# A change to a kernel

A Trainium2 kernel in Tile. Each change is traced through the code before it is run; then its result is given, and at the end why.

## The inputs

From the reference program:

~~~python
D_MODEL = 1024
BATCH = 1
SEQ = 256
DEPTH = 2
M_HEADS = 4
M_HEAD_DIM = 256
M_WIDTH = M_HEADS * M_HEAD_DIM
M_CHUNK = 128
CONV_WIDTH = 5
ATT_SLOTS = 8
ATT_HEAD_DIM = 64
ATT_PATTERNS = ((128, 1), (512, 4), (2048, 16))
N_PATTERNS = 3
ATT_HEADS = ATT_SLOTS * N_PATTERNS
ATT_WIDTH = ATT_HEADS * ATT_HEAD_DIM
ATT_OUT = ATT_SLOTS * ATT_HEAD_DIM
D_FF = -(-8 * D_MODEL // (3 * 256)) * 256
DN_ALPHA = (2 * DEPTH) ** 0.25
DN_BETA = (8 * DEPTH) ** -0.25
LN_EPS = 1e-5
NEG = -1e30
IN_SECTIONS = (2 * M_WIDTH, M_WIDTH, M_WIDTH, 4 * M_HEADS, 3 * ATT_WIDTH, 2 * D_MODEL)
N_IN = sum(IN_SECTIONS)
SSM_HEAD_DIM = 64
SSM_HEADS = D_MODEL // SSM_HEAD_DIM
SSM_WIDTH = SSM_HEADS * SSM_HEAD_DIM
SSM_GROUPS = 2
SSM_STATE = 128
SSM_CONV = 7
SSM_CHUNK = 128
ATTN_HEAD_DIM = 64
ATTN_HEADS = D_MODEL // ATTN_HEAD_DIM
ATTN_KV_HEADS = ATTN_HEADS // 4
ATTN_WIDTH = ATTN_HEADS * ATTN_HEAD_DIM
KV_WIDTH = ATTN_KV_HEADS * ATTN_HEAD_DIM
WINDOW = 128
ATTN_BLOCK = 128
def setup_inputs(seed=0):
    out = dict(first_inputs(seed))
    for name, value in second_inputs(seed + 1).items():
        if name != "x":
            out[name + "_2"] = value
    return out
def setup_inputs(seed=0):
    import zlib
    import numpy as np
    out = dict(_drawn_inputs(seed))
    spreads = {}
    factors = {'conv_w': 3.649,
     'conv_b': 64.0,
     'gn_w': 32.603,
     'b_ada': 3.549,
     'conv_b_2': 3.745,
     'attn_sink_2': 8.0,
     'ffn_conv_b_2': 8.0}
    for name, (base, spread) in spreads.items():
        noise = np.random.default_rng([zlib.crc32(name.encode()), seed]).standard_normal(out[name].shape)
        drawn = base * np.exp(spread * noise) if base else spread * noise
        out[name] = __import__('jax').numpy.asarray(drawn.astype(out[name].dtype))
    for name, factor in factors.items():
        out[name] = (out[name] * factor).astype(out[name].dtype)
    return out
~~~

## The kernel

This version passes the check below. Parts that the changes do not touch are left out, as marked.

~~~python
# ... lines 1 to 4 stand in the diff
from concourse import mybir
from concourse._compat import with_exitstack
F32 = mybir.dt.float32
F32R = mybir.dt.float32r
AF = mybir.ActivationFunctionType
ALU = mybir.AluOpType
AX = mybir.AxisListType
P = 128
T = 256
D = 1024
# ... lines 15 to 18 left out
LN_EPS = 1e-5
# ... lines 20 to 25 left out
C_ID, C_TU, C_TL, C_MK = 0, 128, 256, 384
# ... lines 27 to 34 left out
EARLY = [("m_o", 0, 0), ("m_v", 0, 0), ("m_o", 0, 1), ("m_v", 0, 1), ("a_v", 0, 0)]
def mixer1_chunks(l):
    out = []
    if l == 0:
        out += [d + (0,) for d in EARLY] + [d + (1,) for d in EARLY[:3]]
    for hp in range(2):
        if l == 0:
            out += [("m_v", l, 1, 1)] * hp
        else:
            out += [(nm, l, hp, kh) for nm in ("m_o", "m_v") for kh in range(2)]
        for h in (2 * hp, 2 * hp + 1):
            for kh, nm in enumerate(("m_q", "m_k")):
                out += [(nm, l, h)] + [("a_v", l, h, kh)] * (h < 3 and (l, h, kh) != (0, 0, 0))
# ... lines 48 to 52 left out
    out += [("w_o", l, hf, kh) for hf in range(2) for kh in range(2)]
    return out
def ffn1_chunks(l):
    out = [("w13p", l, kh) for kh in range(2)] + [("w13", l, f) for f in range(2, NF)]
    out += [("w2", l, c) for c in range(11)]
    return out
def mixer2_chunks(l):
    out = [("zp", l, kh) for kh in range(2)]
# ... lines 61 to 65 left out
def ffn2_chunks(l):
    out = [("upp", l, kh) for kh in range(2)] + [("up", l, f) for f in range(2, NF)]
# ... lines 68 to 71 left out
def spread(main, extra, first, last):
    out = list(main[:first])
    n, m, done = last - first, len(extra), 0
    for i in range(first, last):
        out.append(main[i])
        while done < m * (i + 1 - first) // n:
            out.append(extra[done])
            done += 1
    return out + list(main[last:])
def make_plan():
    first = [("ada", 0, SEC[n], q) for q in range(4) for n in ("sc1", "sh1")]
    plan = []
    for l in range(DEPTH):
        m1 = spread(mixer1_chunks(l), ada_chunks(l, ["g1", "sc2", "sh2"]), 20, 46)
        plan += m1 if l else (first[:2] + m1[:2] + first[2:4] + m1[2:3] + first[4:6] + m1[3:5] +
                                 first[6:] + m1[5:])
        nxt = ada_chunks(l + 1, ["sc1", "sh1"]) if l + 1 < DEPTH else []
        plan += spread(ffn1_chunks(l), ada_chunks(l, ["g2"]) + nxt, 2, 26)
    for l in range(DEPTH):
        plan += mixer2_chunks(l) + ffn2_chunks(l)
    return plan
APART = [("w13p", l, kh) for l in range(DEPTH) for kh in range(2)] + [("upp", l, 0) for l in range(DEPTH)]
# ... lines 94 to 100 left out
def host_arrays(inp):
    w = {k: np.ascontiguousarray(v) for k, v in inp.items()}
    plan = make_plan()
    ws = np.empty((len(plan), P, 2048), np.float32)
# ... lines 105 to 117 left out
    for i, d in enumerate(plan):
# ... lines 119 to 181 left out
        ws[i] = o
# ... lines 183 to 201 left out
    perm = np.concatenate([r(0, T, 2), r(1, T, 2)])
    bt = np.empty((8, P, 2, 512), np.float32)
    for tt in range(2):
        qi = perm[tt * P:(tt + 1) * P]
        for g, (win, dil) in enumerate(PATTERNS):
            kj = perm if g == 0 else qi
# ... lines 208 to 222 left out
    res = {
        "x": w["x"].reshape(2, P, D).transpose(1, 0, 2), "c": w["c"].reshape(8, P).T, "crow": w["c"].reshape(1, D), "ws": ws, "pv1": pv1, "pv2": pv2,
# ... lines 225 to 229 left out
def two_blocks_kernel(ctx: ExitStack, tc: tile.TileContext, a: dict, out: bass.AP, stop=None):
    nc = tc.nc
    V, S, G, PE = nc.vector, nc.scalar, nc.gpsimd, nc.tensor
    plan = make_plan()
    cp = ctx.enter_context(tc.tile_pool(name="const", bufs=1))
# ... lines 235 to 243 left out
    def tmp(shape, name, dt=F32, bufs=None, parts=P):
        tp, shared = cur["tp"], cur["shared"]
        size = 4 * int(np.prod(shape))
        if size > 256:
            size = next(z for z in shared if z >= size)
            return tp.tile([parts] + list(shape), dt, tag=f"s{size}", name=name, bufs=shared[size])
        return tp.tile([parts] + list(shape), dt, tag=f"t{size}", name=name, bufs={128: 4, 256: 9}.get(size, 8))
    def bank(name):
        return sm.tile([P, 512], F32, tag="sm", name=name)
    def lbank(name):
        return lin.tile([P, 512], F32, tag="lin", name=name)
    cst = cp.tile([P, N_CST], F32, name="cst")
    x = cp.tile([P, 2, D], F32, name="xres")
    for tt in range(2):
        nc.sync.dma_start(x[:, tt], a["x"][:, tt])
    crow = tmp([D], "crow")
    trow = tmp([D], "trow")
    c1 = tmp([D], "crow1", parts=1)
    S.dma_start(c1, a["crow"])
    S.dma_start(cst[:, :P], a["cst"][:, :P])
    ident = cst[:, C_ID:C_ID + P]
# ... lines 265 to 271 left out
    halves_ = tmp([P], "halves", parts=1)
    V.memset(halves_, 0.5)
# ... lines 274 to 277 left out
    for l in range(DEPTH):
        pv1.append(cp.tile([P, a["pv1"].shape[2]], F32, name=f"pv1_{l}"))
        pv2.append(cp.tile([P, a["pv2"].shape[2]], F32, name=f"pv2_{l}"))
        rw2.append(cp.tile([P, 80], F32, name=f"rw2_{l}"))
    S.dma_start(pv1[0], a["pv1"][0])
    def late_params():
        nc.sync.dma_start(cst[:, P:], a["cst"][:, P:])
        nc.sync.dma_start(cact, a["c"])
        tc0 = cp.tile([P, 8], F32, name="tc0")
        S.activation(tc0, cact, AF.Tanh, scale=0.5)
        V.scalar_tensor_tensor(tc0, tc0, 1.0, cact, ALU.add, ALU.mult)
        V.tensor_scalar(cact, tc0, 0.5, None, ALU.mult)
        nc.sync.dma_start(pv1[1], a["pv1"][1])
        for l in range(DEPTH):
            nc.sync.dma_start(pv2[l], a["pv2"][l])
            nc.sync.dma_start(rw2[l], a["rows2"][l:l + 1, :].to_broadcast([P, 80]))
    def rowbc(l, off, n, tag, bufs):
# ... lines 295 to 306 stand in the diff
    skew = dp.tile([P, 16 * 512], F32, tag="skew", name="skew", bufs=1)
    def rel_table():
        oh = tmp([512], "oh", parts=33)
        rb = tmp([16], "relb", parts=33)
        G.dma_start(oh, a["onehot"])
        G.dma_start(rb, a["relb"])
        ps = bank("rel")
        PE.matmul(ps[0:16, :], rb, oh, start=True, stop=True)
        rt = tmp([512], "rt", parts=16)
# ... lines 316 to 319 left out
    st = {"emitted": 0, "used": 0, "cap": len(plan)}
# ... lines 321 to 323 left out
    def ada_step(d, raw):
        _, l, sec, q = d
        if sec not in (2, 5):
            if q == 0:
                ada[l, sec] = tmp([8], f"adap{sec}", bufs=1)
            for i in range(2):
                ct = 2 * q + i
                src = raw[:, i * D:(i + 1) * D]
                V.tensor_tensor_reduce(src, src, crow, 1.0, pv1[l][:, 136 + sec * 8 + ct:137 + sec * 8 + ct], ALU.mult,
                                       ALU.add, ada[l, sec][:, ct:ct + 1])
# ... lines 334 to 337 left out
        for i in range(2):
            kt = 2 * q + i
            src = raw[:, i * D:(i + 1) * D]
            if kt == 0:
                V.tensor_scalar(acc, src, cact[:, 0:1], None, ALU.mult)
            else:
                V.scalar_tensor_tensor(acc, src, cact[:, kt:kt + 1], acc, ALU.mult, ALU.add)
        if q < 3:
            return
        gt = tmp([D], "grow", bufs=2)
        G.dma_start(gt, a["rows1"][l:l + 1, sec * D:(sec + 1) * D].to_broadcast([P, D]))
        ada[l, sec] = gt
        def spread_rows():
            for hf in range(2):
                ps = bank("adag")
                PE.matmul(ps, ones, acc[:, hf * 512:(hf + 1) * 512], start=True, stop=True)
# ... lines 354 to 360 stand in the diff
            if e[0] == 0:
# ... lines 362 to 368 stand in the diff
        halves = []
        apart = d in APART
        if apart:
            his, los = (big(nm, F32R, (P, 2, 1024)) for nm in ("hib", "lob"))
        for j in range(2):
            src = raw[:, j * 1024:(j + 1) * 1024]
            if apart:
                hi, lo = his[:, j], los[:, j]
# ... lines 377 to 384 stand in the diff
        while st["emitted"] < min(n, st["cap"]):
            emit_load(st["emitted"])
            st["emitted"] += 1
    def cap_at(d):
        st["cap"] = plan.index(d)
    deferred = []
    def defer(n, fn):
        deferred.append([n, fn])
    def tick():
        for e in deferred:
            e[0] -= 1
        while True:
            e = next((e for e in deferred if e[0] <= 0), None)
            if e is None:
# ... lines 399 to 404 left out
    def chunk(*d):
        i = st["used"]
        while plan[i][0] == "ada":
            i += 1
        assert plan[i] == d, (plan[i], d)
        st["used"] = i + 1
        ahead, j = 0, i + 1
        while ahead < LOOKAHEAD and j < len(plan):
            ahead += plan[j][0] != "ada"
            j += 1
        ensure(j)
        return ready.pop(i)
    def mm3(outp, sh, sl, mh, ml, first, last):
        PE.matmul(outp, sh, mh, start=first, stop=False)
        PE.matmul(outp, sh, ml, start=False, stop=False)
        PE.matmul(outp, sl, mh, start=False, stop=last)
    def half_views(half, n):
        return tuple(t_.rearrange("p (k n) -> p k n", n=n) for t_ in half)
    def lin_st(w, u, nk=8):
# ... lines 424 to 426 left out
        for half in w:
            hi, lo = half_views(half, 1024 // nk)
            for c in range(8 // nk):
                if o % 2 == 0:
                    banks.append(lbank("lst"))
                ob = banks[-1][:, (o % 2) * T:(o % 2) * T + T]
                o += 1
                for kt in range(nk):
                    mm3(ob, hi[:, kt, c * P:(c + 1) * P], lo[:, kt, c * P:(c + 1) * P], uh[:, kt, :], ul[:, kt, :],
                        kt == 0, kt == nk - 1)
        return banks
    def mv_part(k, half, tt, u, outs, perm=False, first=0, last=7):
        hi, lo = half_views(half, 512)
        for i in range(2):
            kt = k + i
            sl = []
            for t_ in u:
                v = t_[:, kt, :]
                sl.append(v.rearrange("p (i r) -> p r i", r=2)[:, tt, :] if perm else v[:, tt * P:(tt + 1) * P])
            PE.matmul(outs[tt], sl[0], hi[:, i, :], start=kt == first, stop=False)
            PE.matmul(outs[tt], sl[0], lo[:, i, :], start=False, stop=False)
            PE.matmul(outs[tt], sl[1], hi[:, i, :], start=False, stop=kt == last)
    def lin_mv(ws, u, outs, perm=False):
        run = lambda k, half, tt: mv_part(k, half, tt, u, outs, perm)
        parts = [(k0 + 2 * j, half) for k0, w in ws for j, half in enumerate(w)]
        if len(ws) > 1:
            for tt in range(2):
                for k, half in parts:
                    run(k, half, tt)
        else:
# ... lines 457 to 472 stand in the diff
            ev = tmp([512], "ltv")
            S.activation(ev, outs[tt], AF.Copy)
            for c in range(4):
                PE.transpose(res[c // 2][:, (c % 2) * T + tt * P:(c % 2) * T + (tt + 1) * P], ev[:, c * P:(c + 1) * P],
                             ident)
        return res
    def unit(us, half, tt, act, outs, first, last):
        hi, lo = half_views(half, 512)
        for i, (kt, hf) in enumerate(us):
# ... lines 482 to 485 left out
            PE.matmul(o, sh, lo[:, i, :], start=False, stop=False)
            PE.matmul(o, sl, hi[:, i, :], start=False, stop=kt == last)
    def lin_units(w, us, act, outs, first, last):
        for j, half in enumerate(w):
            for tt in range(2):
                unit(us[2 * j:2 * j + 2], half, tt, act, outs, first, last)
# ... lines 492 to 494 left out
    def pinned():
        traced = nc.cur_bb.bb.instructions
        n0 = len(traced)
        yield
        prev = {}
        for i in traced[n0:]:
            e = i.engine
            if e in engines:
                if e in prev:
                    tc.add_manual_dep(i, prev[e].name, mybir.DependencyInfo(
                        mybir.DependencyClass.NoSync, mybir.DependencyReason.DATA), reason="pinned")
                prev[e] = i
        pins.clear()
        pins.update(prev)
    def load_next():
        st["cap"] = st["emitted"] + 1
        ensure(st["cap"])
    def cross(tail, norm, first):
        ws, act, outs, k0, k1, res, hfs = tail
        parts = [(us[2 * j:2 * j + 2], half) for w, us in ws for j, half in enumerate(w)]
        ln, tr = norm
        u = new_u() if tr else None
        vouts = []
        def head(tt):
            vouts.append(lbank("ltt"))
            for i, half in enumerate(first_w):
                mv_part(2 * i, half, tt, u, vouts)
        with pinned():
            for us, half in parts:
                unit(us, half, 0, act, outs, k0, k1)
# ... lines 525 to 527 left out
            for us, half in parts[:4]:
                unit(us, half, 1, act, outs, k0, k1)
# ... lines 530 to 533 left out
            if tr:
                tr(0, u)
            for us, half in parts[4:]:
                unit(us, half, 1, act, outs, k0, k1)
            if first:
                load_next()
                first_w = [half for d in first for half in chunk(*d)]
            res(hfs[-1], 1)
            ln(1)
            if first:
                head(0)
                tr(1, u)
                head(1)
        st["cap"] = len(plan)
        if first:
            j, k = st["emitted"], 0
            while k < LOOKAHEAD:
                k += plan[j][0] != "ada"
                j += 1
            with tc.issue_after(pins[V.engine]), tc.issue_after(pins[S.engine]):
                ensure(j)
        return u, vouts
    def transpose_to(src, dst, scale, bias, tt):
        tk = slice(tt * P, (tt + 1) * P)
        for g in range(2):
            ps = bank("tr")
            uf = tmp([4, P], "uf")
            for i in range(4):
                ct = 4 * g + i
                PE.transpose(ps[:, i * P:(i + 1) * P], src[:, ct * P:(ct + 1) * P], ident)
            for i in range(4):
                ct = 4 * g + i
                sc, pc = scale[:, ct:ct + 1], ps[:, i * P:(i + 1) * P]
                if bias is None:
                    S.activation(uf[:, i, :], pc, AF.Copy, scale=sc)
                else:
                    S.activation(uf[:, i, :], pc, AF.Identity, scale=sc, bias=bias[:, ct:ct + 1])
            hi, lo = (t_[:, 4 * g:4 * g + 4, tk] for t_ in dst)
            S.activation(hi, uf, AF.Copy)
            V.tensor_tensor(lo, uf, hi.bitcast(F32), ALU.subtract)
# ... lines 574 to 577 left out
    def norm_stats(tt, hf, stats):
        V.bn_stats(stats[:, tt, hf, :], x[:, tt, hf * 512:(hf + 1) * 512])
    def layer_norm(stats, tt, gr=None, br=None):
        mv = tmp([2], "lnmv")
        rs = tmp([1], "lnrs")
        V.bn_aggr(mv, stats[:, tt, :, :].rearrange("p a b -> p (a b)"))
        V.tensor_scalar(rs, mv[:, 1:2], LN_EPS, None, ALU.add)
        powm(rs, rs, 1)
        if gr is None:
            return V.tensor_scalar(x[:, tt, :], x[:, tt, :], mv[:, 0:1], rs, ALU.subtract, ALU.mult)
        else:
            V.scalar_tensor_tensor(x[:, tt, :], x[:, tt, :], mv[:, 0:1], gr, ALU.subtract, ALU.mult)
            for c in (slice(0, 512), slice(512, D)):
                V.scalar_tensor_tensor(x[:, tt, c], x[:, tt, c], rs, br[:, c], ALU.mult, ALU.add)
    def affine(l, which):
        gr = rowbc(l, 6 * D + which * 2 * D, D, "gb", 1)
        for tt in range(2):
            G.tensor_tensor(out=x[:, tt, :], in0=x[:, tt, :], in1=gr, op=ALU.mult)
        br = rowbc(l, 6 * D + which * 2 * D + D, D, "gb", 1)
        for tt in range(2):
            G.tensor_tensor(out=x[:, tt, :], in0=x[:, tt, :], in1=br, op=ALU.add)
    def u_coef(l, half, gb):
        sh, sc = ada[l, 3 * half], ada[l, 3 * half + 1]
        s1 = tmp([8], "us1")
        V.tensor_scalar(s1, sc, 1.0, None, ALU.add)
        if gb is None:
            return s1, sh
        g_, b_ = gb
        b1 = tmp([8], "ub1")
        V.tensor_tensor(b1, b_, s1, ALU.mult)
        V.tensor_tensor(b1, b1, sh, ALU.add)
        s2 = tmp([8], "us2")
        V.tensor_tensor(s2, g_, s1, ALU.mult)
# ... lines 611 to 629 stand in the diff
            V.tensor_scalar(s1, sc[:, c], 1.0, None, ALU.add)
# ... lines 631 to 639 stand in the diff
        y2 = tmp([n], tag + "y2")
        p = tmp([n], tag + "p")
        V.scalar_tensor_tensor(e, xin, -1.0, xin, ALU.mult, ALU.max)
        S.activation(e, e, AF.Exp, scale=-1.0)
        V.tensor_scalar(y, e, 2.0, None, ALU.add)
        V.reciprocal(y, y)
        V.tensor_tensor(y, y, e, ALU.mult)
        V.tensor_tensor(y2, y, y, ALU.mult)
        V.tensor_scalar(p, y2, 2.0 / 17, None, ALU.mult)
# ... lines 649 to 652 left out
    def small_weights(src, n, tag):
        raw = tmp([8 * n], tag + "r", bufs=1)
        hi = tmp([8 * n], tag + "h", F32R, bufs=1)
        lo = tmp([8 * n], tag + "l", F32R, bufs=1)
        nc.sync.dma_start(raw, src)
        S.activation(hi, raw, AF.Copy)
        V.tensor_tensor(lo, raw, hi.bitcast(F32), ALU.subtract)
        return hi.rearrange("p (k n) -> p k n", k=8), lo.rearrange("p (k n) -> p k n", k=8)
    def small_lin(w, u, n):
        hi, lo = w
        zt = bank("smz")
        for kt in range(8):
            mm3(zt[0:n, :T], hi[:, kt, :], lo[:, kt, :], u[0][:, kt, :], u[1][:, kt, :], kt == 0, kt == 7)
        zs_ = tmp([T], "smzs", parts=n)
        V.tensor_copy(zs_, zt[0:n, :T])
        ps = bank("smt")
        for tt in range(2):
            PE.transpose(ps[:, tt * n:(tt + 1) * n], zs_[:, tt * P:(tt + 1) * P], ident[0:n, 0:n])
        return ps
    def conv_silu(ps, nt, cw, cb, ntap, ct0, dst):
        acc = tmp([nt, T], "cacc")
        xin = tmp([nt, T], "cin")
        S.activation(xin, ps.rearrange("p (c t) -> p c t", c=nt), AF.Copy)
        m = ntap // 2
        for c in range(nt):
            src = xin[:, c, :]
            k0 = (ct0 + c) * ntap
            S.activation(acc[:, c, :], src, AF.Identity, scale=cw[:, k0 + m:k0 + m + 1],
                         bias=cb[:, ct0 + c:ct0 + c + 1])
            for j in range(ntap):
                if j == m:
                    continue
                s = j - m
                lo, hi = max(0, -s), min(T, T - s)
                V.scalar_tensor_tensor(acc[:, c, lo:hi], src[:, lo + s:hi + s], cw[:, k0 + j:k0 + j + 1],
                                       acc[:, c, lo:hi], ALU.mult, ALU.add)
# ... lines 689 to 695 stand in the diff
        V.tensor_scalar(gnh, gnw, 0.5, None, ALU.mult)
        z = tmp([2, 16], "zgs")
        z4 = z.rearrange("p t n -> p (t n)").rearrange("p (e x h) -> p e x h", x=2, h=4)
        ls = tmp([16], "ls")
        def gates_a():
            wgt = small_weights(a["wg"][l], 16, "wg")
            bg = rowbc(l, 10 * D, 16, "bg", 1)
            zp = small_lin(wgt, u, 16)
            V.tensor_tensor(z, zp[:, 0:32].rearrange("p (t n) -> p t n", t=2),
# ... lines 705 to 709 left out
            V.scalar_tensor_tensor(ls, ff, 0.0, lp, ALU.min, ALU.subtract)
# ... lines 711 to 715 left out
        def gates_b():
            cu = bank("cum")
# ... lines 718 to 723 left out
            V.tensor_tensor(gg.rearrange("p (e h) -> p e h", h=4), z4[:, :, 0, :],
                            bcum.rearrange("p (e h) -> p e h", h=4), ALU.subtract)
        def gates_c():
            tr = bank("gtr")
            for tt in range(2):
                PE.transpose(tr[0:8, tt * P:(tt + 1) * P], gg[:, tt * 8:tt * 8 + 8], ident)
            gr = tmp([T], "gr8", parts=8)
            V.tensor_copy(gr, tr[0:8, :T])
# ... lines 732 to 738 left out
        def att_values(g, kh):
            if kh == 0 and (l or g):
                avb[:] = [lbank("avl"), lbank("avl")]
            vb = avb
            v = vt[:, g] if g < 2 else vt2
            if l == 0 and g == 0:
                if kh:
                    lin_half(1, chunk("a_v", l, g, 1), u, v, perm=True)
                    va.append(v)
                tick()
                return
            lin_mv([(4 * kh, chunk("a_v", l, g, kh))], u, vb, perm=True)
            tick()
            if kh == 0:
                return
            for tt in range(2):
                S.activation(v[:, tt, :], vb[tt], AF.Copy)
            va.append(v)
# ... lines 757 to 759 left out
        def head(h, qT, kT, v):
            hc = (h % 2) * 256
            s = {}
            def scores():
                sp = bank("ms")
# ... lines 765 to 772 left out
                for d in range(2):
                    for tt in range(2):
                        if d == 0:
                            lo, hi, m0 = (0, 128, 128) if tt == 0 else (0, 256, 0)
                        else:
                            lo, hi, m0 = (0, 256, 256) if tt == 0 else (128, 256, 256)
                        rngs.append((d, tt, lo, hi, m0, 2 * tt + d))
                for d, tt, lo, hi, m0, e in rngs:
                    V.tensor_tensor_reduce(E[:, d, tt, lo:hi], grow[:, d * 4 + h, lo:hi], mk[:, m0:m0 + hi - lo],
                                           -1.0, -2 * NEG, ALU.add, ALU.min, gn[:, e:e + 1])
                for d, tt, lo, hi, m0, e in rngs:
                    S.activation(E[:, d, tt, lo:hi], E[:, d, tt, lo:hi], AF.Exp, scale=-1.0, bias=gn[:, e:e + 1])
                for d, tt, lo, hi, m0, e in rngs:
                    V.tensor_tensor_reduce(E[:, d, tt, lo:hi], E[:, d, tt, lo:hi], sp[:, tt * T + lo:tt * T + hi],
                                           1.0 / 64, 0.0, ALU.mult, ALU.add, den[:, e:e + 1])
                fl = tmp([4], "fl")
                V.tensor_tensor(fl, gn, b4[:, :, h], ALU.subtract)
# ... lines 790 to 800 left out
            def trans():
                tr = bank("mpt")
                for tt in range(2):
                    for c in range(2):
                        PE.transpose(tr[:, c * T + tt * P:c * T + (tt + 1) * P], s["p"][:, tt, c * P:(c + 1) * P],
                                     ident)
                pt = tmp([2, T], "mPT")
                S.activation(pt, tr.rearrange("p (c t) -> p c t", c=2), AF.Copy)
                s["pt"] = pt
            def pv_():
                o = bank("mo")
# ... lines 812 to 816 left out
                mv = tmp([2, 2], "hmv")
                rs = tmp([2], "hrs")
                for tt in range(2):
                    V.bn_stats(stt[:, tt, :], o[:, tt * T:(tt + 1) * T])
                    V.bn_aggr(mv[:, tt, :], stt[:, tt, :])
                V.tensor_scalar(rs, mv[:, :, 1], LN_EPS, None, ALU.add)
                powm(rs, rs, 2)
                hg = tmp([2, T], "hg")
                for tt in range(2):
                    V.tensor_scalar(hg[:, tt, :], o[:, tt * T:(tt + 1) * T], mv[:, tt, 0:1], rs[:, tt:tt + 1],
                                    ALU.subtract, ALU.mult)
                V.scalar_tensor_tensor(hg, oth[:, :, h * 256:(h + 1) * 256], 1.0, hg, ALU.add, ALU.mult)
                s["hg"] = hg
            def fin():
                tr = bank("mht")
                for c in range(2):
                    for tt in range(2):
                        PE.transpose(tr[:, c * T + tt * P:c * T + (tt + 1) * P], s["hg"][:, tt, c * P:(c + 1) * P],
                                     ident)
                for c in range(2):
                    ct = 2 * h + c
                    S.activation(ya[0][:, ct, :], tr[:, c * T:(c + 1) * T], AF.Copy, scale=gnh[:, ct:ct + 1])
                    V.scalar_tensor_tensor(ya[1][:, ct, :], tr[:, c * T:(c + 1) * T], gnh[:, ct:ct + 1],
                                           ya[0][:, ct, :].bitcast(F32), ALU.mult, ALU.subtract)
            for i, fn in enumerate((scores, trans, pv_, fin)):
                defer(1 + i, fn)
        for hp in range(2):
            def o_tail(hp, ob):
                for tt in range(2):
                    S.activation(oth[:, tt, hp * 512:(hp + 1) * 512], ob[tt], AF.Tanh, scale=0.5)
# ... lines 847 to 862 stand in the diff
                        if i != 1:
                            o_tail(i // 2, [dst[i][:, tt, :] for tt in range(2)])
                    gates_a()
                else:
                    tick()
                    tick()
                    lin_half(1, chunk("m_v", 0, 1, 1), u, vs[1])
                    tick()
                v = vs[hp]
            else:
                ob = ob0
                if hp:
                    ob = [lbank("mol"), lbank("mol")]
                    lin_mv([(4 * kh, chunk("m_o", l, hp, kh)) for kh in range(2)], u, ob)
# ... lines 877 to 882 left out
                vb = [lbank("mvl"), lbank("mvl")]
                for kh in range(2):
                    lin_mv([(4 * kh, chunk("m_v", l, hp, kh))], u, vb)
                    tick()
                v = tmp([2, 512], "mv")
                for tt in range(2):
                    S.activation(v[:, tt, :], vb[tt], AF.Copy)
            for h in (2 * hp, 2 * hp + 1):
                qk = []
                for i, nm in enumerate(("m_q", "m_k")):
                    ps, = lin_st(chunk(nm, l, h), u)
                    t_ = tmp([2, T], nm, bufs=2)
                    conv_silu(ps, 2, conv_w, conv_b, 5, 8 * i + 2 * h, t_)
                    qk.append(t_)
# ... lines 897 to 902 left out
        def slots(j, qk):
# ... lines 904 to 907 left out
            def score(i):
                def run():
                    h0 = 64 * i
                    for tt in range(2):
# ... lines 912 to 914 left out
                        sp = bank("as")
# ... lines 916 to 927 left out
            def trans():
                V.reciprocal(r, sums)
                for i in range(2):
                    for b in range(2):
                        tr = bank("apt")
                        for k in range(2):
                            for tt in range(2):
                                PE.transpose(tr[:, k * T + tt * P:k * T + (tt + 1) * P],
                                             s[i, tt][:, (2 * b + k) * P:(2 * b + k + 1) * P], ident)
                        pt = tmp([2, T], "aPT", bufs=4)
                        src = tr.rearrange("p (k t) -> p k t", k=2)
                        if b:
                            S.activation(pt, src, AF.Copy)
                        else:
                            V.tensor_copy(pt, src)
                        s["t", i, b] = pt
            def pv_():
                o = bank("ao")
# ... lines 946 to 951 left out
                for tt in range(2):
                    for i in range(2):
                        e = 2 * tt + i
                        PE.matmul(o[64 * i:64 * i + 64, T + tt * P:T + (tt + 1) * P],
                                  r[:, e:e + 1].to_broadcast([P, 64]), ident, start=True, stop=True)
                rb = tmp([T], "arb")
                S.activation(rb, o[:, T:], AF.Copy)
                os_ = tmp([T], "aos")
                V.tensor_tensor(os_, o[:, :T], rb, ALU.mult)
                src = os_.rearrange("p (r i) -> p r i", r=2)
                dh = yb[0][:, j, :].rearrange("p (i r) -> p r i", r=2)
                dl = yb[1][:, j, :].rearrange("p (i r) -> p r i", r=2)
                S.activation(dh, src, AF.Copy)
                V.tensor_tensor(dl, src, dh.bitcast(F32), ALU.subtract)
            for n_, fn in ((1, score(0)), (2, score(1)), (3, trans), (4, pv_)):
                defer(n_, fn)
        for j in range(4):
            qk = [tmp([2, T], "aqk") for _ in range(3)]
            for g in range(3):
                ps, = lin_st(chunk("a_qk", l, j, g), u)
                src = ps.rearrange("p (c i r) -> p c r i", c=2, r=2)
                dst = qk[g].rearrange("p c (r i) -> p c r i", r=2)
                S.activation(dst[:, 0], src[:, 0], AF.Copy, scale=0.125)
                V.tensor_copy(dst[:, 1], src[:, 1])
# ... lines 976 to 978 left out
        for c in range(8):
            if c % 4 == 0:
                gab.append(big("gab", shape=(P, 4, 2, T)))
            ps, = lin_st(chunk("gab", l, c), u)
            S.activation(gab[c // 4][:, c % 4].rearrange("p x t -> p (x t)"), ps, AF.Tanh, scale=0.5)
            tick()
        flush()
        for c in range(2):
            for i, ps in enumerate(lin_st(chunk("w_b", l, c), yb, nk=4)):
# ... lines 988 to 990 left out
        for c in range(4):
            ps, = lin_st(chunk("w_a", l, c), ya)
# ... lines 993 to 997 left out
            S.activation(mh, ga, AF.Copy)
            V.tensor_tensor(ml, ga, mh.bitcast(F32), ALU.subtract)
        stats = tmp([2, 2, 6], "lnst")
        gr = ada[l, 2]
        yo = {(hf, tt): lbank("wo") for hf in range(2) for tt in range(2)}
        act = lambda kt: tuple(t_[:, kt, :] for t_ in m)
        cs = [(hf, kh) for hf in range(2) for kh in range(2)]
        part = lambda hf, kh: (chunk("w_o", l, hf, kh), [(4 * kh + i, hf) for i in range(4)])
        lin_units(*part(*cs[0]), act, yo, 0, 7)
        cap_at(("w13p", l, 0))
        ws = [part(*c) for c in cs[1:]]
        return stats, (ws, act, yo, 0, 7, lambda hf, tt: residual(yo[hf, tt], hf, tt, gr, stats), (0, 1))
    def residual(yo, hf, tt, gr, stats):
        c = slice(hf * 512, (hf + 1) * 512)
# ... lines 1012 to 1014 left out
        norm_stats(tt, hf, stats)
    def ff_tiles():
        hs = [big("ffh", F32R) for _ in range(3)]
        ls_ = [big("ffl", F32R) for _ in range(3)]
        return lambda kt: (hs[kt // 8][:, kt % 8, :], ls_[kt // 8][:, kt % 8, :])
    def ffn_in(kind, l, u, outs, tail, mid=None):
        for f, ps in enumerate(turned(outs)):
            tail(f, ps)
        for f in range(2, NF):
            tail(f, lin_st(chunk(kind, l, f), u)[0])
            if mid and f == 10:
                mid()
    def ffn_out(kind, l, act, res, nxt):
        outs = {(hf, tt): lbank("ffo") for hf in range(2) for tt in range(2)}
        for c in range(8):
            lin_units(chunk(kind, l, c), w2_units(c), act, outs, 0, NF - 1)
# ... lines 1031 to 1036 left out
        ws = [(chunk(kind, l, c), w2_units(c)) for c in (8, 9, 10)]
        return ws, act, outs, 0, NF - 1, lambda hf, tt: res(outs[hf, tt], hf, tt), (1,)
    def ffn1(l, u, outs):
        act = ff_tiles()
        def tail(f, ps):
            th = tmp([T], "fth")
            S.activation(th, ps[:, :T], AF.Tanh, scale=0.5)
            V.scalar_tensor_tensor(th, th, 1.0, ps[:, :T], ALU.add, ALU.mult)
            gt = tmp([T], "fgt")
            V.tensor_tensor(gt, th, ps[:, T:], ALU.mult)
            fh, fl = act(f)
            S.activation(fh, gt, AF.Copy)
            V.tensor_tensor(fl, gt, fh.bitcast(F32), ALU.subtract)
        ffn_in("w13", l, u, outs, tail, rel_table if l == DEPTH - 1 else None)
# ... lines 1051 to 1066 stand in the diff
            stats, tail = mixer1(l, u, outs)
        u, outs = cross(tail, ln_norm(stats, u_coef(l, 1, (pv[:, 104:112], pv[:, 112:120]))),
                        [("w13p", l, kh) for kh in range(2)])
        affine(l, 0)
        stats, tail = ffn1(l, u, outs)
        gb = (pv[:, 120:128], pv[:, 128:136])
    def rms_sum(tt, hf, ss):
        j = tmp([512], "rsq")
        S.activation(j, x[:, tt, hf * 512:(hf + 1) * 512], AF.Square, accum_out=ss[:, tt, hf:hf + 1])
    def rms_rstd(ss, tt):
        rs = tmp([1], "rrs")
        V.tensor_tensor(rs, ss[:, tt, 0:1], ss[:, tt, 1:2], ALU.add)
        V.tensor_scalar(rs, rs, 1.0 / D, RMS_EPS, ALU.mult, ALU.add)
        powm(rs, rs, 1)
        return rs
    def rms_norm(ss, w, before=None):
        xn = {}
        def ln(tt):
            if before:
                before(tt)
            rs = rms_rstd(ss, tt)
            xn[tt] = tmp([D], "xn")
            V.tensor_scalar(xn[tt], x[:, tt, :], rs, None, ALU.mult)
# ... lines 1090 to 1093 left out
    def last_ln(tt):
        layer_norm(stats, tt, gr, br)
        for hf in range(2):
            rms_sum(tt, hf, ss)
    zp = lambda l: [("zp", l, kh) for kh in range(2)]
    u, outs = cross(tail, rms_norm(ss, pv2[0][:, 0:8], last_ln), zp(0))
# ... lines 1100 to 1102 left out
    def mixer2(l, u, zouts):
# ... lines 1104 to 1130 left out
        def acum():
            cu = bank("acu")
# ... lines 1133 to 1140 left out
        def arows():
            tr = bank("atr")
            for tt in range(2):
                PE.transpose(tr[0:32, tt * P:(tt + 1) * P], ac[:, tt, :], ident)
            ar = tmp([T], "ar32", parts=32)
            V.tensor_copy(ar, tr[0:32, :T])
# ... lines 1147 to 1153 left out
        def cb_prep(g):
            def run():
                ps = bank("cb")
# ... lines 1157 to 1160 left out
                def masked(dst, src, tri):
                    V.scalar_tensor_tensor(dst, src, 0.25, tri, ALU.mult, ALU.mult)
                for d, tri in ((0, triU), (1, triL)):
                    masked(t_[:, d, 0:128], ps[:, 0:128], tri)
                    S.activation(t_[:, d, 128:256], ps[:, 128 * (d + 1):128 * (d + 2)], AF.Copy, scale=0.25)
# ... lines 1166 to 1168 left out
        def xs_trans(i, xt):
            def run():
                tr = bank("xst")
                for tt in range(2):
                    for c in range(2):
                        PE.transpose(tr[:, tt * T + c * P:tt * T + (c + 1) * P], xt[:, c, tt * P:(tt + 1) * P], ident)
                xq = tmp([2, 256], "xq")
                S.activation(xq, tr.rearrange("p (t c) -> p t c", t=2), AF.Copy, scale=0.5)
# ... lines 1177 to 1188 left out
        def ssd_quarter(i, xt):
            s = {}
            def mats(h):
                def run():
# ... lines 1193 to 1201 left out
                    for d in range(2):
                        col = slice(16 * d + h, 16 * d + h + 1)
# ... lines 1204 to 1212 left out
            def prod(pr):
                def run():
                    if pr == 0:
                        s["y"] = bank("sy")
# ... lines 1217 to 1223 left out
                    ct = 2 * i + pr
                    V.scalar_tensor_tensor(ysb[:, ct, :], xt[:, pr, :], dsk[:, ct:ct + 1], o, ALU.mult, ALU.add)
# ... lines 1226 to 1228 left out
        def group_norm(g):
            def run():
                ss = bank("gss")
                js = []
                for c in (4 * g, 4 * g + 2):
# ... lines 1234 to 1237 left out
                    js.append(j)
# ... lines 1239 to 1244 left out
                powm(rt, rt, 2)
                rs = bank("grs")[:, :T]
                for tt in range(2):
                    PE.matmul(rs[:, tt * P:(tt + 1) * P], rt[:, tt:tt + 1].to_broadcast([P, P]), ident, start=True,
                              stop=True)
                for c in (4 * g, 4 * g + 2):
                    for k in range(2):
                        V.scalar_tensor_tensor(ysb[:, c + k, :], ysb[:, c + k, :], snh[:, c + k:c + k + 1], rs,
                                               ALU.mult, ALU.mult)
                    hi, lo = (t_[:, c:c + 2, :] for t_ in mixs)
                    S.activation(hi, ysb[:, c:c + 2, :], AF.Copy)
                    V.tensor_tensor(lo, ysb[:, c:c + 2, :], hi.bitcast(F32), ALU.subtract)
# ... lines 1257 to 1260 left out
        def attn(c):
            s = {}
            wts = {}
            def load(i):
                def run():
                    wts[i] = tmp([2, 384], "wtab")
                    src = bass.AP(tensor=skew.tensor, offset=skew.offset + (4 * c + 2 * i) * 512 + 127,
                                  ap=[[16 * 512 - 1, P], [512, 2], [1, 384]])
                    nc.sync.dma_start(wts[i], src)
# ... lines 1270 to 1274 left out
            def score(i):
                def run():
# ... lines 1277 to 1279 left out
                    sp = bank("qs")
# ... lines 1281 to 1293 left out
            def trans(i):
                def run():
                    tr = bank("qtr")
                    for tt in range(2):
                        for k in range(2):
                            PE.transpose(tr[:, k * T + tt * P:k * T + (tt + 1) * P], s[i][:, tt, k * P:(k + 1) * P],
                                         ident)
                    pt = tmp([2, T], "qPT", bufs=4)
                    if i % 2:
                        S.activation(pt, tr.rearrange("p (k t) -> p k t", k=2), AF.Copy)
                    else:
                        V.tensor_copy(pt, tr.rearrange("p (k t) -> p k t", k=2))
                    s["t", i] = pt
                return run
            def pv_():
# ... lines 1309 to 1315 left out
                rp = bank("qrt")
                for e in range(8):
                    pr, i, tt = e // 4, e % 2, (e // 2) % 2
                    c0 = 4 * pr + 2 * i + tt
                    PE.matmul(rp[64 * i:64 * i + 64, pr * T + tt * P:pr * T + (tt + 1) * P],
                              r[:, c0:c0 + 1].to_broadcast([P, 64]), ident, start=True, stop=True)
                rb = tmp([2, T], "qrb")
                S.activation(rb, rp.rearrange("p (i t) -> p i t", i=2), AF.Copy)
                s["rb"] = rb
            def pv2_():
                o = bank("qo")
# ... lines 1327 to 1333 left out
            def fin():
                on = tmp([2, T], "qon")
                V.tensor_tensor(on, s["o"].rearrange("p (i t) -> p i t", i=2), s["rb"], ALU.mult)
                hi, lo = (t_[:, 2 * c:2 * c + 2, :] for t_ in mixa)
                S.activation(hi, on, AF.Copy)
                V.tensor_tensor(lo, on, hi.bitcast(F32), ALU.subtract)
# ... lines 1340 to 1349 left out
        def q_tail(c, ps):
            qt = tmp([2, T], "q2t")
            S.activation(qt, ps.rearrange("p (c t) -> p c t", c=2), AF.Copy, scale=0.125)
# ... lines 1353 to 1355 left out
        def pump(n, m=0):
            for _ in range(n):
                if queue:
                    queue.pop(0)()
            for _ in range(m):
                if aqueue:
                    aqueue.pop(0)()
        def do_z(c, ps):
            t_ = tmp([2, T], "zth")
            S.activation(t_, ps.rearrange("p (c t) -> p c t", c=2), AF.Tanh, scale=0.5)
            V.scalar_tensor_tensor(zs[:, 2 * c:2 * c + 2, :], t_, 1.0, ps.rearrange("p (c t) -> p c t", c=2), ALU.add, ALU.mult)
        def st(kind, *d):
            return lin_st(chunk(kind, l, *d), u)[0]
        for c, ps in enumerate(turned(zouts)):
# ... lines 1370 to 1375 left out
        ps = st("x", 0)
# ... lines 1377 to 1379 left out
        ps = st("k2")
# ... lines 1381 to 1386 left out
        for tt in range(2):
            o = vb[:, tt * 256:(tt + 1) * 256]
            for j, half in enumerate(w):
                hi, lo = half_views(half, 256)
# ... lines 1391 to 1410 left out
        outs = {(hf, tt): lbank("wo2") for hf in range(2) for tt in range(2)}
# ... lines 1412 to 1425 left out
    def ffn2(l, u, outs):
# ... lines 1427 to 1429 left out
        def tail(f, ps):
# ... lines 1431 to 1451 left out
    for l in range(DEPTH):
        if l:
            u, outs = cross(tail, rms_norm(ss, pv2[l][:, 0:8]), zp(l))
        ss, tail = mixer2(l, u, outs)
        u, outs = cross(tail, rms_norm(ss, pv2[l][:, 8:16]), [("upp", l, kh) for kh in range(2)])
        ss, tail = ffn2(l, u, outs)
    fw = tmp([D], "gb", bufs=1)
    G.dma_start(fw, a["fnw"].to_broadcast([P, D]))
    def finish(tt):
        rs = rms_rstd(ss, tt)
        for hf in range(2):
# ... lines 1463 to 1481 left out
~~~

## The check

Each version is built for the chip and then run in the instruction-level simulator with its race detector on. The run must end, and the outputs must be finite and agree with the reference within bounds. A version can fail by a data race, a semaphore race, a deadlock, NaN or inf, wrong values, a read of memory that it has not written, or a refusal by the build. The simulator fills memory that was never written with NaN and refuses most reads of bytes that still belong to an earlier tile. Tile gives a tile its slot at its first write; tiles of one tag take their slots in the order in which the code first writes them, while other ready work may be reordered; a deadlock over slots is found when the kernel is built. The race detector takes semaphore waits and drains, with what follows from them, as order. Queue order serves between TensorE's matmuls and transposes, except in the row-tile case below; on another engine it does not order a compute instruction's write after an earlier compute instruction's read, whatever the distance. It also counts as data races, when nothing orders them, two engines on one PSUM bank and 32-partition quadrant, reads included; two matmuls from different row tiles of one tiling mode into one bank and quadrant; and two Pool instructions in which different Q7 cores both read or both write the same 16 partitions, the cores being counted from each operand's start partition. A wait on an engine's compute instruction covers its earlier compute instructions. Most reads of SBUF or PSUM bytes last written under another tensor's name are refused, padding included.

## Change 1, to the kernel above

~~~diff
--- before.py
+++ after.py
@@ -1,4 +1,5 @@
 from contextlib import ExitStack, contextmanager
+from functools import partial
 import numpy as np
 import concourse.bass as bass
 import concourse.tile as tile
@@ -295,12 +296,6 @@
         t_ = tmp([n], tag)
         G.dma_start(t_, a["rows1"][l:l + 1, off:off + n].to_broadcast([P, n]))
         return t_
-    for hf in range(2):
-        h = slice(hf * 512, (hf + 1) * 512)
-        ps = bank("cbc")
-        PE.matmul(ps, halves_, c1[:, h], start=True, stop=True)
-        S.activation(trow[:, h], ps, AF.Tanh)
-        V.scalar_tensor_tensor(crow[:, h], trow[:, h], 1.0, ps, ALU.add, ALU.mult)
     def powm(dst, src, n):
         G.tensor_tensor(out=dst, in0=src, in1=mhalf[:, :n], op=ALU.pow)
     scrt = dp.tile([16, 512], F32, tag="scrt", name="scrt", bufs=1)
@@ -354,7 +349,7 @@
                 V.tensor_tensor(gt[:, hf * 512:(hf + 1) * 512], ps, gt[:, hf * 512:(hf + 1) * 512], ALU.add)
         ada_wait.append([4, spread_rows])
     ada_wait = []
-    def emit_load(i):
+    def emit_load(i, hold=None):
         d = plan[i]
         for e in list(ada_wait):
             e[0] -= 1
@@ -362,7 +357,12 @@
                 ada_wait.remove(e)
                 e[1]()
         raw = wp.tile([P, 2048], F32, tag="raw", name="raw", bufs=3)
-        nc.sync.dma_start(raw, a["ws"][i])
+        if i < 3:
+            for j in range(2):
+                h = slice(1024 * j, 1024 * j + 1024)
+                nc.sync.dma_start(raw[:, h], a["ws"][i][:, h])
+        else:
+            nc.sync.dma_start(raw, a["ws"][i])
         if d[0] == "ada":
             ada_step(d, raw)
             return
@@ -377,8 +377,13 @@
             else:
                 hi = wp.tile([P, 1024], F32R, tag="hi", name="hi", bufs=6)
                 lo = wp.tile([P, 1024], F32R, tag="lo", name="lo", bufs=6)
-            S.activation(hi, src, AF.Copy)
-            V.tensor_tensor(lo, src, hi.bitcast(F32), ALU.subtract)
+            steps = [partial(S.activation, hi, src, AF.Copy),
+                     partial(V.tensor_tensor, lo, src, hi.bitcast(F32), ALU.subtract)]
+            if hold is None:
+                for fn in steps:
+                    fn()
+            else:
+                hold += steps
             halves.append((hi, lo))
         ready[i] = halves
     def ensure(n):
@@ -457,16 +462,17 @@
             for k, half in parts:
                 for tt in range(2):
                     run(k, half, tt)
-    def lin_half(kh, w, u, dst, perm=False):
-        outs = [lbank("mvh") for _ in range(2)]
+    def half_tail(kh, w, u, dst, outs, j0=0, perm=False):
         for j, half in enumerate(w):
             for tt in range(2):
-                mv_part(4 * kh + 2 * j, half, tt, u, outs, perm, 4 * kh, 4 * kh + 3)
+                mv_part(4 * kh + 2 * (j + j0), half, tt, u, outs, perm, 4 * kh, 4 * kh + 3)
         for tt in range(2):
             if kh:
                 V.tensor_tensor(dst[:, tt, :], dst[:, tt, :], outs[tt], ALU.add)
             else:
                 S.activation(dst[:, tt, :], outs[tt], AF.Copy)
+    def lin_half(kh, w, u, dst, perm=False):
+        half_tail(kh, w, u, dst, [lbank("mvh") for _ in range(2)], perm=perm)
     def turned(outs):
         res = [lbank("lst") for _ in range(2)]
         for tt in range(2):
@@ -611,19 +617,36 @@
         return s2, b1
     def ln_norm(stats, coef):
         return (lambda tt: layer_norm(stats, tt)), (lambda tt, u: transpose_to(x[:, tt, :], u, *coef, tt))
-    def norm_u0(stats):
+    def norm_u0():
         u = new_u()
-        trs = []
+        stats = tmp([2, 2, 6], "lnst")
+        trs = [bank("tr") for _ in range(4)]
+        sil = []
+        mvs = []
         for tt in range(2):
-            layer_norm(stats, tt)
-        for g in range(4):
-            ps = bank("tr")
-            for k in range(2):
-                for tt in range(2):
-                    ct = 2 * g + k
-                    PE.transpose(ps[:, k * T + tt * P:k * T + (tt + 1) * P], x[:, tt, ct * P:(ct + 1) * P], ident)
-            trs.append(ps)
-        def step(g):
+            for hf in range(2):
+                norm_stats(tt, hf, stats)
+            mv = tmp([2], "lnmv")
+            rs = tmp([1], "lnrs")
+            V.bn_aggr(mv, stats[:, tt, :, :].rearrange("p a b -> p (a b)"))
+            V.tensor_scalar(rs, mv[:, 1:2], LN_EPS, None, ALU.add)
+            powm(rs, rs, 1)
+            mvs.append((mv, rs))
+        for hf in range(2):
+            h = slice(hf * 512, (hf + 1) * 512)
+            ps = lbank("cbc")
+            PE.matmul(ps, halves_, c1[:, h], start=True, stop=True)
+            S.activation(trow[:, h], ps, AF.Tanh)
+            sil.append((h, ps))
+        for tt in range(2):
+            mv, rs = mvs[tt]
+            V.tensor_scalar(x[:, tt, :], x[:, tt, :], mv[:, 0:1], rs, ALU.subtract, ALU.mult)
+            h, ps = sil[tt]
+            V.scalar_tensor_tensor(crow[:, h], trow[:, h], 1.0, ps, ALU.add, ALU.mult)
+            for ct in range(8):
+                PE.transpose(trs[ct // 2][:, (ct % 2) * T + tt * P:(ct % 2) * T + (tt + 1) * P],
+                             x[:, tt, ct * P:(ct + 1) * P], ident)
+        def step(g, between=None):
             sh, sc = ada[0, 0], ada[0, 1]
             c = slice(2 * g, 2 * g + 2)
             s1 = tmp([2], "us1")
@@ -631,9 +654,26 @@
             uf = tmp([2, T], "uf")
             V.tensor_scalar(uf[:, 0], trs[g][:, :T], s1[:, 0:1], sh[:, 2 * g:2 * g + 1], ALU.mult, ALU.add)
             S.activation(uf[:, 1], trs[g][:, T:], AF.Identity, scale=s1[:, 1:2], bias=sh[:, 2 * g + 1:2 * g + 2])
+            if between:
+                between()
             S.activation(u[0][:, c, :], uf, AF.Copy)
             V.tensor_tensor(u[1][:, c, :], uf, u[0][:, c, :].bitcast(F32), ALU.subtract)
-        return u, step
+        st["cap"] = 4
+        ensure(2)
+        hold = []
+        emit_load(2, hold)
+        st["emitted"] = 3
+        hold[0]()
+        step(0, hold[1])
+        hold[2]()
+        hold[3]()
+        ws = [chunk(*d, 0) for d in EARLY[:2]]
+        outs = [[lbank("mvh") for _ in range(2)] for _ in range(2)]
+        for w, o in zip(ws, outs):
+            for tt in range(2):
+                mv_part(0, w[0], tt, u, o, False, 0, 3)
+        st["cap"] = len(plan)
+        return u, (step, ws, outs)
     def log1p_exp_neg(xin, n, tag):
         e = tmp([n], tag + "e")
         y = tmp([n], tag + "y")
@@ -689,7 +729,7 @@
         th = tmp([nt, T], "cth")
         S.activation(th, acc, AF.Tanh, scale=0.5)
         V.scalar_tensor_tensor(dst, th, 1.0, acc, ALU.add, ALU.mult)
-    def mixer1(l, u, ob0=None, step=None):
+    def mixer1(l, u, ob0=None, begun=None):
         pv = pv1[l]
         conv_w, conv_b, gnw = pv[:, 0:80], pv[:, 80:96], pv[:, 96:104]
         gnh = tmp([8], "gnh")
@@ -847,16 +887,18 @@
             if l == 0:
                 if hp == 0:
                     vs = [tmp([2, 512], "mv") for _ in range(2)]
+                    step, ws, obs = begun
                     dst = [oth[:, :, :512], vs[0], oth[:, :, 512:], vs[1], vt[:, 0]]
-                    ensure(2)
-                    step(0)
                     ensure(6)
                     step(1)
                     for i, d in enumerate(EARLY):
                         if i in (2, 4):
                             ensure(3 * i + 1)
                             step(1 + i // 2)
-                        lin_half(0, chunk(*d, 0), u, dst[i], perm=i == 4)
+                        if i < 2:
+                            half_tail(0, ws[i][1:], u, dst[i], obs[i], 1)
+                        else:
+                            lin_half(0, chunk(*d, 0), u, dst[i], perm=i == 4)
                     late_params()
                     for i in range(3):
                         lin_half(1, chunk(*EARLY[i], 1), u, dst[i])
@@ -1051,16 +1093,13 @@
         stats = tmp([2, 2, 6], "lnst")
         return stats, ffn_out("w2", l, act, lambda yo, hf, tt: residual(yo, hf, tt, ada[l, 5], stats),
                               ("m_o", l + 1, 0, 0) if l + 1 < DEPTH else ("zp", 0, 0))
-    stats = tmp([2, 2, 6], "lnst")
-    for tt in range(2):
-        for hf in range(2):
-            norm_stats(tt, hf, stats)
     gb = None
     for l in range(DEPTH):
         pv = pv1[l]
         if l == 0:
-            u, step = norm_u0(stats)
-            stats, tail = mixer1(l, u, step=step)
+            with pinned():
+                u, begun = norm_u0()
+            stats, tail = mixer1(l, u, begun=begun)
         else:
             u, outs = cross(tail, ln_norm(stats, u_coef(l, 0, gb)), [("m_o", l, 0, kh) for kh in range(2)])
             affine(l - 1, 1)
~~~

### Trace

1. The hunks, in order.
 - `partial` is imported.
 - The `cbc` loop that fills `trow` and `crow` leaves the top level.
 - `emit_load` gains `hold`. Loads 0 to 2 become two DMAs each, and the hi/lo split can be deferred.
 - `lin_half` is cut into `half_tail` with `outs` and `j0`.
 - `norm_u0` now makes `stats` and four `tr` banks, runs `cbc` on two `lin` banks, emits loads 0 to 3 under `cap` 4, runs `step(0)`, takes two chunks and opens four `mvh` banks.
 - `mixer1` takes `begun`, drops `ensure(2)` and `step(0)`, and finishes the two open products.
 - The main loop wraps `norm_u0` in `pinned()`.

2. Plan indices for layer 0. `first` is ordered q0 sc1, q0 sh1, q1 sc1, and so on. The concatenation gives:
 - 0, 1: ada q0
 - 2: m_o(0,0,0); 3: m_v(0,0,0)
 - 4, 5: ada q1
 - 6: m_o(0,1,0)
 - 7, 8: ada q2
 - 9, 10: m_v(0,1,0) and a_v(0,0,0)
 - 11, 12: ada q3
 - 13 onward: the rest

 `spread` inserts nothing before position 20, so these places stand.

3. Split DMAs. `h = slice(1024 * j, 1024 * j + 1024)` for j 0 and 1 covers 0:2048, the whole of `raw`. Both sides use the same columns and all 128 partitions. Closed.

4. `hold`. Does late binding send a step to the wrong tile? `partial(S.activation, hi, src, AF.Copy)` binds its values at once. `hold += steps` extends the caller's list to hi0, lo0, hi1, lo1. The calls are `hold[0]()`, then `hold[1]` through `between()`, then 2 and 3. Each hi precedes its lo, and all four run before `chunk` is called. `ready[i] = halves` is set inside `emit_load(2, hold)`. Closed.

5. `crow`. Is it read before it is written? `ada_step` reads `crow` on load 0, emitted by `ensure(2)` at the end of `norm_u0`. Before that, the tt loop writes `crow[:, h]` with `h, ps = sil[tt]`: 0:512 at tt=0 and 512:1024 at tt=1. `trow` is written by the Tanh in the preceding hf loop. No tile of the 4096-byte class is first written in between: the `stats`, `mv` and `rs` tiles are 96, 8 and 4 bytes. Closed.

6. The statistics. `norm_stats` covers both halves for each tt before `bn_aggr`. `mv` and `rs` are kept per tt in `mvs`. The normalised `x[:, tt, :]` is written before the eight transposes of that tt. Transpose ct goes to `trs[ct // 2]` at column `(ct % 2) * T + tt * P`, which matches the reads `trs[g][:, :T]` and `trs[g][:, T:]`. Closed.

7. `lin` banks. Do 2 `cbc` and 4 `mvh` tiles lock up? `cbc` has its last reader in the `crow` write, which precedes every `mvh` write in trace order. The passing code holds four `lin` tiles live (`yo`), so four `mvh` tiles have slots. The next `mvh` pair, at i=2, waits for `obs[0]`, whose readers run at i=0. Since the pins follow trace order per engine, they add no backward edge here. Closed.

8. Accumulation. `mv_part(0, w[0], tt, u, o, False, 0, 3)` covers kt 0 and 1, with start at kt 0. `half_tail(0, ws[i][1:], u, dst[i], obs[i], 1)` gives k = 2*(0+1) = 2, so kt 2 and 3, with stop at 3. Each product has its own bank, so no `first_mm` clears another group's bits (the Trainium skill's PSUM page puts the cleared region at one bank by the quadrants written). `u` columns 0:2 come from `step(0)` and 2:4 from `step(1)`, both earlier. Closed.

9. What is emitted, and when? In `norm_u0`, `st["cap"] = 4` and `ensure(2)` emits 0 and 1. `emit_load(2, hold)` follows with `emitted = 3`. `chunk` for m_o scans to i=2. Its `ensure(j)` is bounded by `min(n, st["cap"])`, so it emits 3 and stops. `chunk` for m_v takes i=3 and its `ensure(j)` emits nothing. `emitted` is 4. Then the cap returns to `len(plan)` with no new `ensure`.

10. In `mixer1`, `ensure(6)` emits 4 and 5 (ada q1). `step(1)` reads ada columns 2:4, written by q1. That is right. Trips i=0 and i=1 call only `half_tail`, which calls neither `chunk` nor `ensure`. `emitted` stays at 6.

11. Trip i=2: `ensure(3 * i + 1)` is `ensure(7)`, which emits index 6 only. Then `step(1 + i // 2)` is `step(2)`, with c = 4:6. It reads `sc[:, c]` in `V.tensor_scalar(s1, sc[:, c], 1.0, None, ALU.add)` and `sh[:, 4:5]`, `sh[:, 5:6]`. Who wrote those? `ada_step` writes `ada[l, sec][:, ct:ct + 1]` with `ct = 2 * q + i`, so columns 4 and 5 come from q=2, plan indices 7 and 8. Neither is emitted yet.

12. Did the earlier code meet this? There, trips 0 and 1 each called `chunk`, with the full cap. The m_v chunk at index 3 looks ahead from j=4. With LOOKAHEAD 2 (its value is left out) it stops after index 9, at j=10, so 7 and 8 were out before `step(2)`. With a value of 1 it would stop at j=7 and the passing code would have had the same hole, so the value is at least 2. The new code moved those two `chunk` calls under the cap of 4, and the lookahead they gave is lost. The next `chunk`, for index 6, is an argument of `lin_half`, after `step(2)`.

13. Can scheduling save it? Loads 7 and 8 are traced after the read, so their column writes are writes after a read and wait for it. On every schedule `step(2)` reads columns 4 and 5 unwritten. The `ada` tile is a 32-byte tile made at q=0, among the first uses of its tag in the printed lines, so its bytes hold the NaN fill rather than older data.

14. Where the NaN goes. `s1` becomes NaN, then `uf`, then `u[0][:, 4:6]` and `u[1][:, 4:6]`. The kh=1 products use kt 4 to 7, so every mixer product of layer 0 is spoiled. Trip i=4 calls `ensure(13)`, which emits 11 and 12 before `step(3)`; that one is sound.

15. Weighing. Load splitting, `hold`, `crow`, banks and accumulation close. The single fault is certain on every schedule: `step(2)` reads modulation columns whose producers come later in the trace. The build has no printed reason to refuse a partly written tile, and Tile orders the later writes behind the read, so no race is expected. The symptom forecast is NaN on the way. The nearest other label for the same event is a read of unwritten memory.

Verdict before the run: it produces NaN or inf (chance of passing: 4 in 100).

### Result

The version read memory that it had not written, or went out of bounds.

~~~text
RuntimeError: Attempt to read data for sbuf tensor adap1_150 (id: 29) accessed memory that's uninitialized
~~~

## Trying a fix

Step 11 already found this. The message's tile `adap1_150` is named by `f"adap{sec}"` with sec 1, the scale `sc` that `step(2)` reads first; `ensure(7)` leaves loads 7 and 8 unemitted. The repair must emit both before the read: the bound has to be 9 at i=2 and stay 13 at i=4.

~~~diff
--- before.py
+++ after.py
@@ -894,5 +894,5 @@
                     for i, d in enumerate(EARLY):
                         if i in (2, 4):
-                            ensure(3 * i + 1)
+                            ensure(2 * i + 5)
                             step(1 + i // 2)
                         if i < 2:
~~~

`2 * i + 5` gives 9 and 13, so q2 fills columns 4 and 5 of both `ada` tiles before `step(2)`, and q3 still precedes `step(3)`. Only chunks 2, 3 and 6 then hold `hi` and `lo` tiles, six of each, which fits `bufs=6`; the two extra loads only pass through `raw`. The first fault may have hidden a slot deadlock or a race around `pinned()` or the open `mvh` banks, which no printed line suggests. Chance of passing: 86 in 100.

The patched version passed the check.

The run confirms that emitting loads 7 and 8 before `step(2)` cures the fault; the patched version was not run on a chip. It gives up no part of the change. "The bound has to be 9 at i=2 and stay 13 at i=4" is too strict: 9 is the least bound that reaches index 8, and at i=4 `chunk` in trip 3 has already emitted 11 and 12. The try also says that the first fault may have hidden a slot deadlock. That was not open for the failing version: such a deadlock is found when the kernel is built, and that version had already reached the simulator. The run does not prove each hunk alone.

## Why change 1 failed

The deciding rule comes from the code: a value's writer must be traced before its reader, since a writer traced later is ordered behind the read. The passing kernel also had `ensure(3 * i + 1)`; what protected the read was the lookahead of `chunk` with no cap, which had emitted 7 and 8 by the call for index 3 at the latest. On a chip (not run) the values could be wrong too: the columns would hold leftover bytes.

The trace in hindsight. The fault named was right, but the outcome named was not: step 15 expected "NaN on the way", while the simulator refused the read itself as uninitialized. Step 11 decided the case, with step 9 giving the emitted count of 4.

Step 14 is false in "Trip i=4 calls `ensure(13)`, which emits 11 and 12". Given the lookahead of at least 2 from step 12, `chunk` for index 9 in trip 3 scans to at least j=14 and has already emitted both; `ensure(13)` emits nothing. The finding stands.

Step 12 rested on the left-out value of `LOOKAHEAD`, bounded there by the passing result. Step 13's fresh bytes in the tag were a guess, which the word "uninitialized" bears out. The failing run reached the simulator, so the build had found no deadlock over slots, and the patched version passed with the same banks and pins; both bear out step 7.

To carry over. When calls that emit loads as a side effect, such as `chunk` with its lookahead, are moved or capped, recount what is emitted before each later read, and check that the explicit `ensure` calls and the lookahead together have emitted every load whose columns the step reads.
